# A change to a kernel

A Trainium2 kernel in Tile. Each change is traced through the code before it is run; then its result is given, and at the end why.

## The inputs

From the reference program:

~~~python
D_MODEL = 1024
BATCH = 1
SEQ = 1024
DEPTH = 1
HEAD_DIM = 64
GRID_W = 64
NA_HEADS = 8
NA_KH_MAX = 8
NA_KW = 16
NA_QCB = NA_KW
NA_SPAN = 2 * NA_KW
SW_HEADS = 8
SW_KV_HEADS = 2
SW_WINDOW = 128
SW_BLOCK = 128
T5_BUCKETS = 32
T5_MAX_DIST = 128
FFN_HIDDEN = -(-8 * D_MODEL // (3 * 256)) * 256
A_W = NA_HEADS * HEAD_DIM
B_QW = SW_HEADS * HEAD_DIM
B_KVW = SW_KV_HEADS * HEAD_DIM
IN_WIDTHS = [A_W, A_W, A_W, B_QW, B_KVW, B_KVW, D_MODEL, D_MODEL]
IN_WIDTH = sum(IN_WIDTHS)
IN_SPLITS = list(np.cumsum(IN_WIDTHS)[:-1])
RMS_EPS = 1e-6
NEG_INF = -1e30
kernel_name = "hybrid_natten_swa_gated_encoder_block"
_drawn_inputs = setup_inputs
def setup_inputs(seed: int = 0) -> dict:
    key = jax.random.key(seed)
    ks = jax.random.split(key, 18)
    f32 = jnp.float32
    def w(k, shape, fan_in):
        return jax.random.normal(k, shape, f32) * fan_in ** -0.5
    def gain(k, shape):
        return 1.0 + 0.05 * jax.random.normal(k, shape, f32)
    return {
        "x": jax.random.normal(ks[0], (BATCH, SEQ, D_MODEL), f32),
        "norm_mix": gain(ks[1], (DEPTH, D_MODEL)),
        "w_in": w(ks[2], (DEPTH, D_MODEL, IN_WIDTH), D_MODEL),
        "q_norm_a": gain(ks[3], (DEPTH, HEAD_DIM)),
        "k_norm_a": gain(ks[4], (DEPTH, HEAD_DIM)),
        "rpb_a": 0.1 * jax.random.normal(ks[5], (DEPTH, 2 * NA_KH_MAX - 1, 2 * NA_KW - 1, NA_HEADS), f32),
        "q_norm_b": gain(ks[6], (DEPTH, HEAD_DIM)),
        "k_norm_b": gain(ks[7], (DEPTH, HEAD_DIM)),
        "sink_b": 1.0 + 0.5 * jax.random.normal(ks[8], (DEPTH, SW_HEADS), f32),
        "t5_table": 0.1 * jax.random.normal(ks[9], (T5_BUCKETS, SW_HEADS), f32),
        "w_branch_a": w(ks[10], (DEPTH, A_W, D_MODEL), A_W),
        "w_branch_b": w(ks[11], (DEPTH, B_QW, D_MODEL), B_QW),
        "w_out": w(ks[12], (DEPTH, D_MODEL, D_MODEL), D_MODEL),
        "norm_ffn": gain(ks[13], (DEPTH, D_MODEL)),
        "w_gate": w(ks[14], (DEPTH, D_MODEL, FFN_HIDDEN), D_MODEL),
        "w_up": w(ks[15], (DEPTH, D_MODEL, FFN_HIDDEN), D_MODEL),
        "w_down": w(ks[16], (DEPTH, FFN_HIDDEN, D_MODEL), FFN_HIDDEN),
    }
def setup_inputs(seed=0):
    import zlib
    import numpy as np
    out = dict(_drawn_inputs(seed))
    spreads = {}
    factors = {'norm_mix': 5.489,
     'q_norm_a': 8.0,
     'k_norm_a': 8.0,
     'rpb_a': 6.878,
     'q_norm_b': 8.0,
     'k_norm_b': 8.0,
     'sink_b': 8.0,
     't5_table': 8.0,
     'norm_ffn': 6.508}
    for name, (base, spread) in spreads.items():
        noise = np.random.default_rng([zlib.crc32(name.encode()), seed]).standard_normal(out[name].shape)
        drawn = base * np.exp(spread * noise) if base else spread * noise
        out[name] = __import__('jax').numpy.asarray(drawn.astype(out[name].dtype))
    for name, factor in factors.items():
        out[name] = (out[name] * factor).astype(out[name].dtype)
    return out
~~~

## The kernel

This version passes the check below. Parts that the changes do not touch are left out, as marked.

~~~python
from contextlib import ExitStack
import numpy as np
import concourse.bass as bass
import concourse.tile as tile
from concourse import mybir
from concourse.masks import make_identity
from concourse._compat import with_exitstack
F32 = mybir.dt.float32
F32R = mybir.dt.float32r
AF = mybir.ActivationFunctionType
ALU = mybir.AluOpType
AX = mybir.AxisListType
T = 1024
D = 1024
FFN = 2816
HD = 64
NEG = -1e30
EPS = 1e-6
@with_exitstack
def block_kernel(ctx, tc, x, xt, small, w_in, rpb, t5, w_ba, w_bb, w_out, w_gate, w_up, w_down,
                 onehot, swmask, namask, out):
    nc = tc.nc
    P = 128
    cst = ctx.enter_context(tc.tile_pool(name="cst", bufs=1))
    big = ctx.enter_context(tc.tile_pool(name="big", bufs=1))
    wp = ctx.enter_context(tc.tile_pool(name="wp", bufs=1))
    psp = ctx.enter_context(tc.tile_pool(name="psp", bufs=1, space=bass.MemoryType.PSUM))
    drp = ctx.enter_context(tc.tile_pool(name="drp", bufs=1, space=bass.MemoryType.DRAM))
    ctx.enter_context(tc.manual_schedule(engines={mybir.EngineType.PE}))
    BANKS = {"pj": 3, "s": 2, "t": 2, "o": 1}
    RING = ("pj", "pj", "s", "s", "t", "t", "pj", "o")
    def bank(tag, name):
        return psp.tile([P, 512], F32, tag=tag, name=name, bufs=BANKS[tag])
    def f(ap):
        return ap.bitcast(F32)
    def split(hi, lo, src, eng=None):
        nc.scalar.copy(hi, src)
        (eng or nc.vector).tensor_tensor(lo, src, f(hi), ALU.subtract)
    NWU = 8
    def w_hi(name):
        return wp.tile([P, 512], F32R, tag="whi", name=name + "h", bufs=NWU)
    def w_lo(name):
        return wp.tile([P, 512], F32R, tag="wlo", name=name + "l", bufs=NWU)
    def w_stage(name):
        return wp.tile([P, 1024], F32, tag="wst", name=name + "s", bufs=2)
    def slot_u(nm, dt=F32):
        return big.tile([P, T], dt, tag="U", name=nm, bufs=8)
    def slot_v(nm, dt=F32):
        return big.tile([P, T], dt, tag="V", name=nm, bufs=8)
    def feature_tiles(nm):
        return (big.tile([P, 8, T], F32R, tag="Lh", name=nm + "h", bufs=1),
                big.tile([P, 8, T], F32R, tag="Ll", name=nm + "l", bufs=1))
    def half_cols(h):
        return slice(h * 512, h * 512 + 512)
    def tok(t):
        return slice(t * P, (t + 1) * P)
    ident = cst.tile([P, P], F32, name="ident")
    make_identity(nc, ident)
    mhalf = cst.tile([P, 8], F32, name="mhalf")
    nc.gpsimd.memset(mhalf, -0.5)
    cols = cst.tile([P, 28], F32, name="cols")
    gmix = cols[:, 0:8]
    gq = {"a": cols[:, 8:9], "b": cols[:, 10:11]}
    gk = {"a": cols[:, 9:10], "b": cols[:, 11:12]}
    nsink = cols[:, 12:20]
    gffn = cols[:, 20:28]
    def rsqrt_mean(dst, ss, n, width):
        nc.gpsimd.tensor_scalar(dst, ss, 1.0 / n, EPS, op0=ALU.mult, op1=ALU.add)
        nc.gpsimd.tensor_tensor(dst, dst, mhalf[:, :width], ALU.pow)
    hTh, hTl = feature_tiles("hT")
    xts = [(slot_u if i < 4 else slot_v)(f"x{i}") for i in range(8)]
    def load_x(i):
        nc.sync.dma_start(xts[i], x[tok(i), :])
    def norm_x(i):
        ss = cst.tile([P, 2], F32, tag="ss", name=f"ssm{i}", bufs=2)
        rs = cst.tile([P, 1], F32, tag="rs", name=f"rsm{i}", bufs=2)
        junk = slot_u(f"junk{i}")
        if i == 0:
            a, b = half_cols(0), half_cols(1)
            nc.scalar.activation(junk[:, a], xts[i][:, a], AF.Square, accum_out=ss[:, 0:1])
            nc.vector.tensor_tensor_reduce(junk[:, b], xts[i][:, b], xts[i][:, b], 1.0, 0.0,
                                           ALU.mult, ALU.add, ss[:, 1:2])
            nc.gpsimd.tensor_tensor(rs, ss[:, 0:1], ss[:, 1:2], ALU.add)
            rsqrt_mean(rs, rs, D, 1)
        else:
            nc.scalar.activation(junk, xts[i], AF.Square, accum_out=ss[:, 0:1])
            rsqrt_mean(rs, ss[:, 0:1], D, 1)
        nc.vector.tensor_scalar_mul(xts[i], xts[i], rs)
    def put_features(k, c, tp):
        nc.scalar.activation(hTh[:, k, c], tp, AF.Copy, scale=gmix[:, k:k + 1])
        nc.vector.scalar_tensor_tensor(hTl[:, k, c], tp, gmix[:, k:k + 1], f(hTh[:, k, c]),
                                       op0=ALU.mult, op1=ALU.subtract)
    def load_small():
        nc.sync.dma_start(cols, small)
        nc.vector.tensor_scalar_mul(nsink, nsink, -1.0)
        for b in "ab":
            nc.vector.tensor_scalar_mul(gq[b], gq[b], HD ** -0.5)
    def features(p):
        tps = [bank("st"[b // 2], f"tp{p}_{b}") for b in range(4)]
        for j in range(2):
            for k in range(8):
                nc.tensor.transpose(tps[k % 4][:, tok(2 * (k // 4) + j)], xts[2 * p + j][:, tok(k)], ident)
        for k in range(8):
            put_features(k, slice(p * 256, p * 256 + 256), tps[k % 4][:, (k // 4) * 256:(k // 4) * 256 + 256])
    warm = cst.tile([P, 1], F32, name="warm")
    nc.scalar.activation(warm, mhalf[:, 0:1], AF.Exp)
    load_x(0)
    load_x(1)
    load_small()
    o_dram = drp.tile([8 * P, T], F32, name="o_dram")
    swe = drp.tile([8, 512], F32, name="swe")
    nae = drp.tile([64, 744], F32, name="nae")
    vnat = drp.tile([2 * T, HD], F32, name="vnat")
    order = [("na", 0), ("sw", 0), ("na", 1), ("sw", 1), ("na", 2), ("na", 3)]
    def group_columns(kind, idx):
        if kind == "na":
            return ((128 * idx, 128), (512 + 128 * idx, 128), (1024 + 128 * idx, 128)), 2, 2
        return ((1536 + 256 * idx, 256), (2048 + 64 * idx, 64), (2176 + 64 * idx, 64)), 4, 1
    class GroupWeights:
        def __init__(self, gi, spare=()):
            self.gi, self.spare = gi, spare
            self.ranges = group_columns(*order[gi])[0]
            self.st, self.his, self.los = [], [], []
        def load(self, u):
            st = (self.spare[u - 2] if self.spare and u > 1 else w_stage(f"wg{self.gi}_{u}"))[:, :768]
            st = st.rearrange("p (k c) -> p k c", k=2)
            c0 = 0
            for off, w in self.ranges:
                nc.sync.dma_start(st[:, :, c0:c0 + w],
                                  w_in[0, u * 256:(u + 1) * 256, off:off + w].rearrange("(k p) c -> p k c", p=P))
                c0 += w
            self.st.append(st)
        def split(self, k):
            hi, lo = w_hi(f"wg{self.gi}_{k}"), w_lo(f"wg{self.gi}_{k}")
            split(hi[:, :384], lo[:, :384], self.st[k // 2][:, k % 2, :], nc.gpsimd if k % 2 and self.gi > 1 else nc.vector)
            self.his.append(hi)
            self.los.append(lo)
        def all(self):
            for u in range(4):
                self.load(u)
                self.split(2 * u)
                self.split(2 * u + 1)
            return self
    groups = {}
    ready = set()
    att = {}
    def pop(pending):
        if pending:
            pending.pop(0)()
            if len(pending) == 1:
                pending.pop(0)()
    def projection(gi, weights, pending, after=None):
        kind, idx = order[gi]
        ap = att["pool"]
        b = "a" if kind == "na" else "b"
        _, nq, nk = group_columns(kind, idx)
        nh, nqk = nq + nk, (nq + nk) * HD
        his, los = weights.his, weights.los
# ... lines 159 to 161 left out
        k1 = [slot_v(f"k1{gi}_{j}", F32R) for j in range(nk)]
        k2 = [slot_v(f"k2{gi}_{j}", F32R) for j in range(nk)]
        groups[gi] = (q, k1, k2, v)
        qns, late_v = [], []
        def layout(s0):
            sw = kind == "sw"
            def spot(tp, rows, j):
                return tp[rows, :].rearrange("p (r s c) -> p s r c", s=4, r=16)[:, j] if sw else tp[rows, tok(j)]
            def rows16(z):
                return z.rearrange("p (r x) -> p r x", r=16) if sw else z
            def put(z, rows):
                if not sw:
                    return z[rows, s0 * P:(s0 + 4) * P]
                return z[rows, :].rearrange("p (r h x) -> p r h x", r=16, h=2)[:, :, s0 // 4, :]
            def put_both(z, own, oth, src, g):
                nc.scalar.activation(put(z, own), rows16(src), AF.Copy, scale=g)
                nc.vector.scalar_tensor_tensor(put(z, oth), rows16(src), g, f(put(z, own)),
                                               op0=ALU.mult, op1=ALU.subtract)
            def pair(p_):
                tq = bank("pj", f"tq{gi}_{s0}_{p_}")
                for j in range(4):
                    nc.tensor.transpose(spot(tq, slice(0, P), j), qns[s0 + j][:, tok(p_)], ident)
                for e in range(2):
                    own, oth = slice(e * HD, e * HD + HD), slice(HD - e * HD, 2 * HD - e * HD)
                    put_both(q[2 * p_ + e], own, oth, tq[own, :], gq[b][own, :])
            def keys():
                tk = bank("pj" if gi else "o", f"tk{gi}_{s0}")
                for j in range(4):
                    nc.tensor.transpose(spot(tk, slice(0, nk * HD), j), qns[s0 + j][:, nq * HD:nqk], ident)
                for e in range(nk):
                    own, oth = slice(e * HD, e * HD + HD), slice(HD - e * HD, 2 * HD - e * HD)
                    put_both(k1[e], own, oth, tk[own, :], gk[b][own, :])
                    for c in ([slice(0, T)] if s0 and kind == "sw" else
                              [slice(s0 * P, s0 * P + 512)] if kind == "na" else []):
                        nc.sync.dma_start(f(k2[e][oth, c]), f(k1[e][own, c]))
                        nc.sync.dma_start(f(k2[e][own, c]), f(k1[e][oth, c]))
            def done():
                if s0 == 4:
                    if late_v:
                        split(v[0][:, :, 0, :], v[0][:, :, 1, :], late_v.pop())
                    ready.add(gi)
            return [keys] + [lambda p_=p_: pair(p_) for p_ in range(nq // 2)] + [done]
        for t in range(8):
            ps = bank("pj", f"pj{gi}_{t}")
            for k in range(8):
                lh, ll = hTh[:, k, tok(t)], hTl[:, k, tok(t)]
                nc.tensor.matmul(ps[:, :384], lh, his[k][:, :384], start=(k == 0), stop=False)
                nc.tensor.matmul(ps[:, :384], lh, los[k][:, :384], start=False, stop=False)
                nc.tensor.matmul(ps[:, :384], ll, his[k][:, :384], start=False, stop=(k == 7))
                if (t % 4, k) in ((0, 6), (1, 3), (2, 1)):
                    pop(pending)
                if after and t == 6 and k in (3, 7):
                    after.load(k // 4)
                if after and t == 7 and k:
                    after.split(k - 1)
                    if k in (2, 4):
                        after.load(k // 2 + 1)
                yield 0.489
            ss = ap.tile([P, 8], F32, tag="ss", name=f"ss{gi}_{t}", bufs=2)
            qn = ap.tile([P, 320], F32, tag="qn", name=f"qn{gi}_{t}", bufs=5)
            nc.scalar.activation(qn[:, :nqk], ps[:, :nqk], AF.Square)
            nc.vector.tensor_reduce(ss[:, :nh], qn[:, :nqk].rearrange("p (h e) -> p h e", e=HD),
                                    axis=AX.X, op=ALU.add)
            rsqrt_mean(ss[:, :nh], ss[:, :nh], HD, nh)
            if kind == "na":
                for j in range(nk):
                    split(v[j][:, t, 0, :], v[j][:, t, 1, :], ps[:, nqk + j * HD:nqk + j * HD + HD])
            else:
                vs = ap.tile([P, HD], F32, tag="vs", name=f"vs{gi}_{t}", bufs=2)
                nc.scalar.copy(vs, ps[:, nqk:384])
                dst = vnat[idx * T + t * 8:idx * T + t * 8 + 1, :]
                nc.sync.dma_start(bass.AP(dst.tensor, dst.offset, [[64 * HD, 16], [HD, 8], [1, HD]]), vs)
                if t == 7:
                    vr = slot_v(f"vr{gi}")[:, :512].rearrange("p (b e) -> p b e", e=HD)
                    nc.sync.dma_start(vr, vnat[idx * T:(idx + 1) * T, :].rearrange("(b p) e -> p b e", p=P))
                    late_v.append(vr)
            nc.vector.tensor_mul(qn[:, :nqk].rearrange("p (h e) -> p h e", e=HD),
                                 ps[:, :nqk].rearrange("p (h e) -> p h e", e=HD),
                                 ss[:, :nh].unsqueeze(2).to_broadcast([P, nh, HD]))
            qns.append(qn)
            if after and t == 7:
                after.split(7)
            if t % 4 == 3:
                pending += layout(t - 3)
    def load_units(nm, src, n):
        st = w_stage(nm).rearrange("p (k c) -> p k c", c=P)
        nc.sync.dma_start(st[:, :n, :], src.rearrange("(k p) c -> p k c", p=P))
        blocks = []
        for u in range(n // 4):
            hi, lo = w_hi(f"{nm}_{u}"), w_lo(f"{nm}_{u}")
            split(hi, lo, st[:, 4 * u:4 * u + 4, :].rearrange("p k c -> p (k c)"))
            blocks += [(hi[:, tok(kk)], lo[:, tok(kk)]) for kk in range(4)]
        return blocks
    def product(ps, blocks, mh, ml, c):
        n = len(blocks)
        for k, (wh, wl) in enumerate(blocks):
            nc.tensor.matmul(ps, wh, mh[k][:, c], start=(k == 0), stop=False)
            nc.tensor.matmul(ps, wh, ml[k][:, c], start=False, stop=False)
            nc.tensor.matmul(ps, wl, mh[k][:, c], start=False, stop=(k == n - 1))
            yield 0.648
    def run(gen):
        for _ in gen:
            pass
    hTh_k, hTl_k = [hTh[:, k] for k in range(8)], [hTl[:, k] for k in range(8)]
    def gate_weights(br, d):
        off = (2304, 3328)[br] + d * P
        return load_units(f"wg{br}{d}", w_in[0, :, off:off + P], 8)
    early = {}
    o_rows = {}
    def load_o(r):
        o_rows[r] = slot_u(f"oTh{r}", F32R), slot_v(f"oTl{r}", F32R)
        st = w_stage(f"ol{r}")
        nc.sync.dma_start(st, o_dram[tok(r), :])
        split(*o_rows[r], st)
    def filler(pending):
        for gi in range(1, len(order)):
# ... lines 278 to 281 left out
        for d, br in ((0, 1), (1, 1), (0, 0)):
            wg_next = None
            for half in range(2):
# ... lines 285 to 287 left out
                for k, cost in enumerate(product(pg, wg, hTh_k, hTl_k, half_cols(half))):
                    if (half, k) in ((0, 6), (1, 3), (2, 1)):
                        pop(pending)
                    yield cost
                if br:
                    raw = wp.tile([P, 512], F32, tag=("whi", "wlo")[half], name=f"graw{d}_{half}", bufs=NWU)
                    (nc.vector.tensor_copy if half else nc.scalar.copy)(raw, pg)
                    early[d, br, half] = raw
            wg = wg_next
    pending = []
    w0_stage = [slot_u("wst2"), slot_u("wst3")]
    weights = {gi: GroupWeights(gi, w0_stage if gi == 0 else ()) for gi in range(len(order))}
    norm_x(0)
    norm_x(1)
    idle = bank("o", "idle")
    for i in range(26):
        nc.tensor.transpose(idle[:, tok(i % 4)], ident, ident)
    features(0)
    for u in range(2):
        weights[0].load(u)
    load_x(2)
    for u in range(2, 4):
        weights[0].load(u)
    for k in range(8):
        weights[0].split(k)
    for i in range(3, 8):
        load_x(i)
    with tc.tile_pool(name="at", bufs=1) as ap:
        att["pool"] = ap
        first = projection(0, weights[0], pending, weights[1])
        for i, _ in enumerate(first):
            if i in (7, 23, 39):
                norm_x((i + 9) // 8)
                norm_x((i + 17) // 8)
            if i in (13, 28, 44):
                features((i + 4) // 16)
            if i == 30:
                for h in range(8):
                    src = rpb[h:h + 1, :, :]
                    nc.sync.dma_start(nae[8 * h:8 * h + 8, :].rearrange("p (a b) -> p a b", b=24),
                                      bass.AP(src.tensor, src.offset, [[1, 8], [31, 31], [1, 24]]))
        anti = ap.tile([P, P], F32, name="anti")
        nc.gpsimd.memset(anti, 0.0)
        nc.gpsimd.affine_select(out=anti, in_=anti, compare_op=ALU.not_equal, fill=1.0,
                                base=-(P - 1), pattern=[[1, P]], channel_multiplier=1)
        def window_table():
            oh = ap.tile([P, 512], F32, tag="bias", name="oh", bufs=2)
            swm = ap.tile([P, 512], F32, tag="bias", name="swm", bufs=2)
            t5s = ap.tile([P, 8], F32, name="t5s")
            nc.scalar.dma_start(oh[:32, :], onehot)
            nc.scalar.dma_start(swm[:8, :], swmask)
            nc.scalar.dma_start(t5s[:32, :], t5)
            pe = bank("t", "pswe")
            nc.tensor.matmul(pe[:8, :], t5s[:32, :8], oh[:32, :], start=True, stop=True)
            nc.vector.tensor_add(swm[:8, :], pe[:8, :], swm[:8, :])
            nc.sync.dma_start(swe, swm[:8, :])
        window_table()
        def bias_table(kind, h):
            raw = ap.tile([P, 384], F32, tag="braw", name=f"br{kind}{h}", bufs=1)
            if kind == "na":
                src, steps = nae[8 * h:8 * h + 1, 0:384], [[24, 16], [744, 8], [1, 384]]
            else:
                src, steps = swe[h:h + 1, 0:384], [[1, P], [1, 384]]
            nc.sync.dma_start(raw, bass.AP(src.tensor, src.offset, steps))
            bt = ap.tile([P, 768], F32, tag="bias", name=f"b{kind}{h}", bufs=2)
            if kind == "na":
                nc.sync.dma_start(bt, namask)
            pb = bank("t", f"pb{kind}{h}")
            nc.tensor.matmul(pb[:, :384], anti, raw, start=True, stop=True)
            if kind == "sw":
                nc.vector.tensor_copy(bt[:, :384], pb[:, :384])
                return lambda qb: bt[:, 128:384] if qb == 0 else (bt[:, 0:256] if qb == 7 else bt[:, 0:384])
            v = pb[:, :384].rearrange("p (a d b) -> p d a b", a=16, d=3)
            for o in (0, 384):
                nc.vector.tensor_add(
                    bt[:, o:o + 384].rearrange("p (d a b) -> p d a b", d=3, a=16), v,
                    bt[:, o:o + 384].rearrange("p (d a b) -> p d a b", d=3, a=16))
            return lambda qb: bt[:, 512:768] if qb == 0 else (bt[:, 384:640] if qb == 7 else bt[:, 0:384])
        heads = []
        for gi, (kind, idx) in enumerate(order):
# ... lines 368 to 371 left out
        def scores(hd, qb):
# ... lines 373 to 381 left out
            E = ap.tile([P, 388], F32, tag="E", name="E" + nm_, bufs=5)
            nm = ap.tile([P, 2], F32, tag="nm", name="nm" + nm_, bufs=5)
            sw = hd["kind"] == "sw"
            sk = nsink[:, hd["h"]:hd["h"] + 1]
            nc.vector.tensor_tensor_reduce(E[:, :n], s[:, :n], hd["bias"](qb), -1.0, sk if sw else 1e30,
                                           ALU.add, ALU.min, nm[:, 0:1])
# ... lines 388 to 395 left out
        def flip(hd, kb):
# ... lines 397 to 399 left out
            tp = bank("t", "tp" + nm_)
            for j, qq in enumerate(range(q0, q1 + 1)):
                ko = (kb - max(0, qq - 1)) * P
                nc.tensor.transpose(tp[:, tok(j)], hd["E"][qq][:, ko:ko + P], ident)
            ph = ap.tile([P, 384], F32R, tag="ph", name="ph" + nm_, bufs=4)
            pl = ap.tile([P, 384], F32R, tag="pl", name="pl" + nm_, bufs=4)
            split(ph[:, :n], pl[:, :n], tp[:, :n])
            hd["P"][kb] = (ph, pl)
        def store_half(hd, half):
            gi, e = hd["gi"], hd["hl"] % 2
            pair = (gi, hd["hl"] // 2)
            if pair not in of_tiles:
                of_tiles[pair] = ap.tile([P, T], F32, tag="of", name=f"of{gi}_{hd['hl']}", bufs=1)
            of = of_tiles[pair]
            own, oth = slice(e * HD, e * HD + HD), slice(HD - e * HD, 2 * HD - e * HD)
            O = hd["O"][half]
            if hd["kind"] == "na":
                dst, sh = of[own, half_cols(half)], lambda z: z
            else:
                dst = of[own, :].rearrange("p (s r c) -> p r s c", r=16, s=8)[:, 8 * half:8 * half + 8]
                sh = lambda z: z.rearrange("p (r s c) -> p r s c", r=8, s=8)
            nc.scalar.copy(dst, sh(O[oth, :]))
            nc.vector.tensor_add(dst, sh(O[own, :]), dst)
            if e == 1 and half == 1:
                row = ((0 if hd["kind"] == "na" else 4) + hd["h"] // 2) * P
                nc.sync.dma_start(o_dram[row:row + P, :], of)
# ... lines 426 to 444 left out
        done_chunks = [0.0, 0]
        def fill(target):
            done_chunks[0] = max(done_chunks[0], target)
            while done_chunks[1] < done_chunks[0]:
                if next(fill_it, None) is None:
                    done_chunks[1] = 1 << 30
                done_chunks[1] += 1
        steps = [(hd, qb) for hd in heads for qb in range(8)]
        n = len(steps)
        blocks = [(hd, kb) for hd in heads for kb in range(8)]
        LT, LP = 3, 5
# ... lines 456 to 460 left out
        for gi, (kind, _) in enumerate(order):
# ... lines 462 to 487 left out
    ypool = yp.enter_context(tc.tile_pool(name="yp", bufs=1))
    yT = ypool.tile([P, 8, T], F32, name="yT")
    sgs = {}
    def load_branch(d, br):
        return load_units(f"wb{br}{d}", (w_ba, w_bb)[br][0, :, tok(d)], 4)
    def gate(d, br):
        done = (d, br, 0) in early
        wg = None if done else gate_weights(br, d)
        for half in range(2):
            if not done:
                pg = bank(("pj", "s")[1 - br], f"pg{d}_{br}_{half}")
                run(product(pg, wg, hTh_k, hTl_k, half_cols(half)))
            else:
                pg = early[d, br, half]
            sg = ypool.tile([P, 512], F32, tag="sg", name=f"sg{d}_{br}_{half}", bufs=3)
            nc.scalar.activation(sg, pg, AF.Sigmoid)
            sgs[d, br, half] = sg
    def branch(d, br, halves=(0, 1)):
        if (d, br) not in branch_weights:
            branch_weights[d, br] = load_branch(d, br)
        wbr = branch_weights[d, br]
        oh_, ol_ = ([o_rows[4 * br + j][z] for j in range(4)] for z in range(2))
        for half in halves:
            c = half_cols(half)
            pb = bank("s" if (d, br) == (1, 1) else ("t", "t", "o", "pj")[2 - 2 * br + half], f"pb{d}_{br}_{half}")
            run(product(pb, wbr, oh_, ol_, c))
            sg = sgs.pop((d, br, half))
            if br == 1:
                nc.vector.tensor_mul(yT[:, d, c], pb, sg)
            else:
                nc.vector.tensor_mul(sg, pb, sg)
                nc.gpsimd.tensor_add(yT[:, d, c], yT[:, d, c], sg)
# ... lines 520 to 530 left out
        for br in (1, 0):
# ... lines 532 to 536 left out
        for half in range(2) if d == 7 else ((0, 1),):
# ... lines 538 to 543 left out
    x1_dram = drp.tile([D, T], F32, name="x1_dram")
    u_dram = drp.tile([77 * P, 512], F32, name="u_dram")
    x1 = [slot_v(f"x1_{m}") for m in range(8)]
    for m in range(8):
        nc.scalar.dma_start(x1[m], xt[tok(m), :])
    yh_k, yl_k = [yh[:, k] for k in range(8)], [yl[:, k] for k in range(8)]
    hp = ctx.enter_context(tc.tile_pool(name="hp", bufs=1))
    ones = hp.tile([P, P], F32, name="ones")
    nc.gpsimd.memset(ones, 1.0)
    rsb = [hp.tile([P, 512], F32, name=f"rsb{h}") for h in range(2)]
    LO, HI = half_cols(0), half_cols(1)
    sums = []
    def scratch(nm):
        return hp.tile([P, 512], F32, tag="S", name=nm, bufs=8)
    def scratch2(nm):
        return hp.tile([P, 1024], F32, tag="e4", name=nm, bufs=6)
    def w_stage2(nm):
        return hp.tile([P, 1024], F32, tag="wf", name=nm, bufs=2)
    def halves(z):
        return z[:, LO], z[:, HI]
    def ffn_norm(half, ss):
        for j in range(4):
            nc.tensor.matmul(ss[:, j:j + 1], sums[half][:, tok(j)], ones[:, 0:1], start=True, stop=True)
        rs = hp.tile([P, 4], F32, tag="rs", name=f"rs{half}", bufs=2)
        nc.vector.tensor_scalar(rs, ss[:, 0:4], 1.0 / D, EPS, op0=ALU.mult, op1=ALU.add)
        nc.gpsimd.tensor_tensor(rs, rs, mhalf[:, 0:4], ALU.pow)
        dg = scratch(f"dg{half}")
        for j in range(4):
            nc.vector.tensor_scalar_mul(dg[:, tok(j)], ident, rs[:, j:j + 1])
        return dg
    def spread_norm(half, dg, rb):
        for j in range(4):
            nc.tensor.matmul(rb[:, tok(j)], ones, dg[:, tok(j)], start=True, stop=True)
        nc.scalar.copy(rsb[half], rb)
# ... lines 578 to 580 left out
    def token_sums(j):
        b11, b12 = halves(x1[j])
        b21, b22 = halves(x1[j + 4])
        ta, tb = scratch2(f"ta{j}"), scratch2(f"tb{j}")
        t1, t2 = halves(ta)
        t3, t4 = halves(tb)
        nc.vector.tensor_tensor(t1, b12, b11, ALU.subtract)
        nc.vector.tensor_tensor(t2, b22, t1, ALU.subtract)
        nc.vector.tensor_tensor(t3, b22, b12, ALU.subtract)
        nc.vector.tensor_tensor(t4, b21, t2, ALU.subtract)
        return {6: t2, 7: t3, 5: t1, 3: b22, 4: t4}
# ... lines 592 to 594 left out
    for half in range(2):
# ... lines 596 to 621 left out
    fh = big.tile([P, 8, T], F32R, tag="Lh", name="mvh", bufs=1)
    fl = big.tile([P, 8, T], F32R, tag="Ll", name="mvl", bufs=1)
# ... lines 624 to 628 left out
    NF = FFN // P
    ORDER = (1, 5, 6, 2, 7, 3, 4)
# ... lines 631 to 635 left out
    class Seven:
        def __init__(self, nm, a, n):
            self.nm, self.n, self.w = nm, n, {}
            self.banks = sets[turn[0] % 2]
            turn[0] += 1
            (a11, a12), (a21, a22) = a
            s = [None] + [scratch(f"s{i}{nm}")[:, :n * P].rearrange("p (j c) -> p j c", c=P) for i in range(1, 5)]
            nc.vector.tensor_tensor(s[1], a21, a22, ALU.add)
            nc.vector.tensor_tensor(s[2], s[1], a11, ALU.subtract)
            nc.vector.tensor_tensor(s[3], a11, a21, ALU.subtract)
            nc.vector.tensor_tensor(s[4], a12, s[2], ALU.subtract)
            self.src = {1: a11, 2: a12, 3: s[4], 4: a22, 5: s[1], 6: s[2], 7: s[3]}
        def weights(self, p):
            hi, lo = w_hi(f"{self.nm}_{p}"), w_lo(f"{self.nm}_{p}")
            split(*(z[:, :self.n * P].rearrange("p (j c) -> p j c", c=P) for z in (hi, lo)), self.src[p])
            return hi, lo
# ... lines 652 to 663 left out
    def gate_up(i):
        st, st2 = w_stage(f"wg{i}_"), w_stage2(f"wu{i}_")
        for t, w in ((st, w_gate), (st2, w_up)):
            nc.sync.dma_start(t.rearrange("p (k c) -> p k c", c=P),
                              w[0, :, tok(i)].rearrange("(k p) c -> p k c", p=P))
        return Seven(f"f{i}", [[z.rearrange("p (j c) -> p j c", c=P) for z in halves(t)] for t in (st, st2)], 4)
    def gated(dst, src, half):
        nc.vector.tensor_mul(dst, src, rsb[half])
        nc.scalar.activation(dst, dst, AF.Silu)
        nc.vector.tensor_mul(dst, dst, rsb[half])
# ... lines 674 to 710 left out
    def in_turn(*gens):
        gens = list(gens)
        while gens:
            gens = [g for g in gens if next(g, gens) is not gens]
# ... lines 715 to 757 left out
def _shape_constants():
# ... lines 759 to 763 left out
    onehot = np.zeros((32, 512), np.float32)
    onehot[bucket, i] = 1.0
    swmask = np.zeros((8, 512), np.float32)
# ... lines 767 to 771 left out
    tiles = []
    for s, edge in ((3, False), (3, True)):
        win = np.clip(8 * s + c - 8, 0, 48)
        for d in (-1, 0, 1):
            col = 8 * (s + d) + c
            ok = rows_ok & (((col[None, :] >= win[:, None]) & (col[None, :] < win[:, None] + 16)) | edge)
            tiles.append(np.where(ok, 0.0, NEG).astype(np.float32))
    return onehot, swmask, np.ascontiguousarray(np.concatenate(tiles, axis=1))
_INS = ["x", "xt", "small", "w_in", "rpb_a", "t5_table", "w_branch_a", "w_branch_b", "w_out",
        "w_gate", "w_up", "w_down"]
def _small(inputs):
    parts = [np.asarray(inputs["norm_mix"])[0].reshape(8, 128).T]
    for name in ("q_norm_a", "k_norm_a", "q_norm_b", "k_norm_b"):
        parts.append(np.tile(np.asarray(inputs[name])[0], 2)[:, None])
    parts.append(np.broadcast_to(np.asarray(inputs["sink_b"]), (128, 8)))
    parts.append(np.asarray(inputs["norm_ffn"])[0].reshape(8, 128).T)
    return np.concatenate(parts, axis=1)
def kernel(**inputs):
# ... lines 790 to 793 left out
    def add(name, a):
        a = np.ascontiguousarray(a)
        arrays[f"in_{name}_dram"] = a
        args.append(nc.dram_tensor(f"in_{name}_dram", a.shape, mybir.dt.from_np(a.dtype), kind="ExternalInput").ap())
    for name in _INS:
        a = _small(inputs) if name == "small" else np.asarray(inputs["x" if name == "xt" else name])
        if name in ("x", "xt"):
            a = a[0].reshape(16, 8, 8, D).transpose(1, 0, 2, 3).reshape(T, D)
        if name == "xt":
            a = a.T
        if name == "rpb_a":
            padded = np.zeros((8, 31, 31), a.dtype)
            padded[:, 8:23, :] = a[0].transpose(2, 0, 1)
            a = padded
        add(name, a)
    for name, a in zip(("onehot", "swmask", "namask"), _shape_constants()):
        add(name, a)
    args.append(nc.dram_tensor("out_0_dram", (D, T), F32, kind="ExternalOutput").ap())
# ... lines 812 to 817 left out
~~~

## The check

Each version is built for the chip and then run in the instruction-level simulator with its race detector on. The run must end, and the outputs must be finite and agree with the reference within bounds. A version can fail by a data race, a semaphore race, a deadlock, NaN or inf, wrong values, a read of memory that it has not written, or a refusal by the build. The simulator fills memory that was never written with NaN and refuses most reads of bytes that still belong to an earlier tile. Tile gives a tile its slot at its first write; tiles of one tag take their slots in the order in which the code first writes them, while other ready work may be reordered; a deadlock over slots is found when the kernel is built.

## Change 1, to the kernel above

~~~diff
--- before.py
+++ after.py
@@ -17,7 +17,7 @@
 NEG = -1e30
 EPS = 1e-6
 @with_exitstack
-def block_kernel(ctx, tc, x, xt, small, w_in, rpb, t5, w_ba, w_bb, w_out, w_gate, w_up, w_down,
+def block_kernel(ctx, tc, xt, small, w_in, rpb, t5, w_ba, w_bb, w_out, w_gate, w_up, w_down,
                  onehot, swmask, namask, out):
     nc = tc.nc
     P = 128
@@ -67,46 +67,53 @@
     def rsqrt_mean(dst, ss, n, width):
         nc.gpsimd.tensor_scalar(dst, ss, 1.0 / n, EPS, op0=ALU.mult, op1=ALU.add)
         nc.gpsimd.tensor_tensor(dst, dst, mhalf[:, :width], ALU.pow)
+    ones = cst.tile([P, P], F32, name="ones")
+    nc.gpsimd.memset(ones, 1.0)
     hTh, hTl = feature_tiles("hT")
-    xts = [(slot_u if i < 4 else slot_v)(f"x{i}") for i in range(8)]
-    def load_x(i):
-        nc.sync.dma_start(xts[i], x[tok(i), :])
-    def norm_x(i):
-        ss = cst.tile([P, 2], F32, tag="ss", name=f"ssm{i}", bufs=2)
-        rs = cst.tile([P, 1], F32, tag="rs", name=f"rsm{i}", bufs=2)
-        junk = slot_u(f"junk{i}")
-        if i == 0:
-            a, b = half_cols(0), half_cols(1)
-            nc.scalar.activation(junk[:, a], xts[i][:, a], AF.Square, accum_out=ss[:, 0:1])
-            nc.vector.tensor_tensor_reduce(junk[:, b], xts[i][:, b], xts[i][:, b], 1.0, 0.0,
-                                           ALU.mult, ALU.add, ss[:, 1:2])
-            nc.gpsimd.tensor_tensor(rs, ss[:, 0:1], ss[:, 1:2], ALU.add)
-            rsqrt_mean(rs, rs, D, 1)
+    xts = [[(slot_v if c else slot_u)(f"x{c}_{j}").rearrange("p (k t) -> p k t", k=2) for j in range(4)]
+           for c in range(2)]
+    both_squares = slot_v("squares")
+    rows_rs = cst.tile([P, 8], F32, name="rows_rs")
+    rows_eps = cst.tile([P, 8], F32, name="rows_eps")
+    wide_rs = [cst.tile([P, 512], F32, name=f"wide_rs{c}") for c in range(2)]
+    def load_x(c, j, kk=None):
+        r = slice(256 * j, 256 * j + 256) if kk is None else tok(2 * j + kk)
+        dst = xts[c][j] if kk is None else xts[c][j][:, kk:kk + 1, :]
+        nc.sync.dma_start(dst, xt[r, half_cols(c)].rearrange("(k p) t -> p k t", p=P))
+    def feature(k, c):
+        x, s = xts[c][k // 2][:, k % 2, :], half_cols(c)
+        nc.scalar.activation(hTh[:, k, s], x, AF.Copy, scale=gmix[:, k:k + 1])
+        nc.vector.scalar_tensor_tensor(hTl[:, k, s], x, gmix[:, k:k + 1], f(hTh[:, k, s]),
+                                       op0=ALU.mult, op1=ALU.subtract)
+        if k == 0:
+            nc.scalar.activation(both_squares[:, s], x, AF.Square)
         else:
-            nc.scalar.activation(junk, xts[i], AF.Square, accum_out=ss[:, 0:1])
-            rsqrt_mean(rs, ss[:, 0:1], D, 1)
-        nc.vector.tensor_scalar_mul(xts[i], xts[i], rs)
-    def put_features(k, c, tp):
-        nc.scalar.activation(hTh[:, k, c], tp, AF.Copy, scale=gmix[:, k:k + 1])
-        nc.vector.scalar_tensor_tensor(hTl[:, k, c], tp, gmix[:, k:k + 1], f(hTh[:, k, c]),
-                                       op0=ALU.mult, op1=ALU.subtract)
+            if k % 2:
+                feature.junk = slot_u(f"junk{c}_{k}")
+            sq = feature.junk[:, half_cols(k % 2)]
+            nc.scalar.activation(sq, x, AF.Square)
+            nc.vector.tensor_add(both_squares[:, s], both_squares[:, s], sq)
+    def row_norm(c, ps):
+        d = slice(4 * c, 4 * c + 4)
+        for j in range(4):
+            nc.tensor.matmul(ps[:, j:j + 1], both_squares[:, tok(4 * c + j)], ones[:, 0:1], start=True, stop=True,
+                             skip_group_check=True)
+        nc.vector.tensor_scalar(rows_rs[:, d], ps, 1.0 / D, EPS, op0=ALU.mult, op1=ALU.add)
+        nc.vector.tensor_scalar(rows_eps[:, d], rows_rs[:, d], EPS, 1.0, op0=ALU.mult, op1=ALU.mult)
+        nc.gpsimd.tensor_tensor(rows_rs[:, d], rows_rs[:, d], mhalf[:, 0:4], ALU.pow)
+    def wide_norm(c, ps):
+        nc.tensor.matmul(ps, ones, both_squares[:, half_cols(c)], start=True, stop=True)
+        nc.vector.tensor_scalar(wide_rs[c], ps, 1.0 / D, EPS, op0=ALU.mult, op1=ALU.add)
+        nc.gpsimd.tensor_tensor(wide_rs[c], wide_rs[c], mhalf[:, 0:1].to_broadcast([P, 512]), ALU.pow)
     def load_small():
-        nc.sync.dma_start(cols, small)
+        nc.scalar.dma_start(cols, small)
         nc.vector.tensor_scalar_mul(nsink, nsink, -1.0)
         for b in "ab":
             nc.vector.tensor_scalar_mul(gq[b], gq[b], HD ** -0.5)
-    def features(p):
-        tps = [bank("st"[b // 2], f"tp{p}_{b}") for b in range(4)]
-        for j in range(2):
-            for k in range(8):
-                nc.tensor.transpose(tps[k % 4][:, tok(2 * (k // 4) + j)], xts[2 * p + j][:, tok(k)], ident)
-        for k in range(8):
-            put_features(k, slice(p * 256, p * 256 + 256), tps[k % 4][:, (k // 4) * 256:(k // 4) * 256 + 256])
     warm = cst.tile([P, 1], F32, name="warm")
     nc.scalar.activation(warm, mhalf[:, 0:1], AF.Exp)
-    load_x(0)
-    load_x(1)
     load_small()
+    load_x(0, 0, 0)
     o_dram = drp.tile([8 * P, T], F32, name="o_dram")
     swe = drp.tile([8, 512], F32, name="swe")
     nae = drp.tile([64, 744], F32, name="nae")
@@ -165,6 +172,17 @@
         qns, late_v = [], []
         def layout(s0):
             sw = kind == "sw"
+            def rev_put(z, own, oth, src, g):
+                if sw:
+                    def to(z, rows):
+                        return z[rows, :].rearrange("p (b r h x) -> p b r h x", b=8, r=2, h=2)[:, :, :, 1 - s0 // 4, :]
+                    src = src.rearrange("p (b r x) -> p b r x", b=8, r=2)[:, :, ::-1, ::-1]
+                else:
+                    def to(z, rows):
+                        return z[rows, s0 * P:(s0 + 4) * P].rearrange("p (b x) -> p b x", b=4)
+                    src = src.rearrange("p (b x) -> p b x", b=4)[:, :, ::-1]
+                nc.scalar.activation(to(z, own), src, AF.Copy, scale=g)
+                nc.vector.scalar_tensor_tensor(to(z, oth), src, g, f(to(z, own)), op0=ALU.mult, op1=ALU.subtract)
             def spot(tp, rows, j):
                 return tp[rows, :].rearrange("p (r s c) -> p s r c", s=4, r=16)[:, j] if sw else tp[rows, tok(j)]
             def rows16(z):
@@ -183,7 +201,7 @@
                     nc.tensor.transpose(spot(tq, slice(0, P), j), qns[s0 + j][:, tok(p_)], ident)
                 for e in range(2):
                     own, oth = slice(e * HD, e * HD + HD), slice(HD - e * HD, 2 * HD - e * HD)
-                    put_both(q[2 * p_ + e], own, oth, tq[own, :], gq[b][own, :])
+                    rev_put(q[2 * p_ + e], own, oth, tq[own, :], gq[b][own, :])
             def keys():
                 tk = bank("pj" if gi else "o", f"tk{gi}_{s0}")
                 for j in range(4):
@@ -201,34 +219,29 @@
                         split(v[0][:, :, 0, :], v[0][:, :, 1, :], late_v.pop())
                     ready.add(gi)
             return [keys] + [lambda p_=p_: pair(p_) for p_ in range(nq // 2)] + [done]
-        for t in range(8):
-            ps = bank("pj", f"pj{gi}_{t}")
-            for k in range(8):
-                lh, ll = hTh[:, k, tok(t)], hTl[:, k, tok(t)]
-                nc.tensor.matmul(ps[:, :384], lh, his[k][:, :384], start=(k == 0), stop=False)
-                nc.tensor.matmul(ps[:, :384], lh, los[k][:, :384], start=False, stop=False)
-                nc.tensor.matmul(ps[:, :384], ll, his[k][:, :384], start=False, stop=(k == 7))
-                if (t % 4, k) in ((0, 6), (1, 3), (2, 1)):
-                    pop(pending)
-                if after and t == 6 and k in (3, 7):
-                    after.load(k // 4)
-                if after and t == 7 and k:
-                    after.split(k - 1)
-                    if k in (2, 4):
-                        after.load(k // 2 + 1)
-                yield 0.489
+        def multiply(ps, t, k):
+            lh, ll = hTh[:, k, tok(t)], hTl[:, k, tok(t)]
+            nc.tensor.matmul(ps[:, :384], lh, his[k][:, :384], start=(k == 0), stop=False)
+            nc.tensor.matmul(ps[:, :384], lh, los[k][:, :384], start=False, stop=False)
+            nc.tensor.matmul(ps[:, :384], ll, his[k][:, :384], start=False, stop=(k == 7))
+        def finish(ps, t):
+            rs, eps = rows_rs[:, t:t + 1], rows_eps[:, t:t + 1]
             ss = ap.tile([P, 8], F32, tag="ss", name=f"ss{gi}_{t}", bufs=2)
             qn = ap.tile([P, 320], F32, tag="qn", name=f"qn{gi}_{t}", bufs=5)
             nc.scalar.activation(qn[:, :nqk], ps[:, :nqk], AF.Square)
             nc.vector.tensor_reduce(ss[:, :nh], qn[:, :nqk].rearrange("p (h e) -> p h e", e=HD),
                                     axis=AX.X, op=ALU.add)
-            rsqrt_mean(ss[:, :nh], ss[:, :nh], HD, nh)
+            nc.gpsimd.tensor_scalar(ss[:, :nh], ss[:, :nh], 1.0 / HD, eps, op0=ALU.mult, op1=ALU.add)
+            nc.gpsimd.tensor_tensor(ss[:, :nh], ss[:, :nh], mhalf[:, :nh], ALU.pow)
             if kind == "na":
                 for j in range(nk):
-                    split(v[j][:, t, 0, :], v[j][:, t, 1, :], ps[:, nqk + j * HD:nqk + j * HD + HD])
+                    src = ps[:, nqk + j * HD:nqk + j * HD + HD]
+                    nc.scalar.activation(v[j][:, t, 0, :], src, AF.Copy, scale=rs)
+                    nc.vector.scalar_tensor_tensor(v[j][:, t, 1, :], src, rs, f(v[j][:, t, 0, :]),
+                                                   op0=ALU.mult, op1=ALU.subtract)
             else:
                 vs = ap.tile([P, HD], F32, tag="vs", name=f"vs{gi}_{t}", bufs=2)
-                nc.scalar.copy(vs, ps[:, nqk:384])
+                nc.scalar.activation(vs, ps[:, nqk:384], AF.Copy, scale=rs)
                 dst = vnat[idx * T + t * 8:idx * T + t * 8 + 1, :]
                 nc.sync.dma_start(bass.AP(dst.tensor, dst.offset, [[64 * HD, 16], [HD, 8], [1, HD]]), vs)
                 if t == 7:
@@ -239,10 +252,54 @@
                                  ps[:, :nqk].rearrange("p (h e) -> p h e", e=HD),
                                  ss[:, :nh].unsqueeze(2).to_broadcast([P, nh, HD]))
             qns.append(qn)
+            return layout(t - 3) if t % 4 == 3 else []
+        if gi == 0:
+            late = None
+            for c in range(2):
+                banks = [bank(*z) for z in ((("pj", "pj0_0"), ("pj", "pj0_1"), ("pj", "pj0_2"), ("o", "pj0_3")),
+                                            (("s", "pj0_4"), ("s", "pj0_5"), ("t", "pj0_6"), ("t", "pj0_7")))[c]]
+                for k in range(8):
+                    for j in range(4):
+                        multiply(banks[j], 4 * c + j, k)
+                        yield 0.489
+                        if late and k * 4 + j == 2:
+                            row_norm(0, late[0][:, 384:388])
+                            for t, ps in enumerate(late):
+                                pending += finish(ps, t)
+                        if late and (k, j) in ((4, 0), (5, 1), (6, 2)):
+                            pop(pending)
+                    if c:
+                        if k in (4, 5, 6, 7):
+                            after.load(k - 4)
+                            after.split(k - 4)
+                late = banks
+            for k in range(4, 8):
+                after.split(k)
+            first_end.append(lambda: [pending.extend(finish(ps, 4 + j)) for j, ps in enumerate(late)])
+            first_end.append(late)
+            return
+        for t in range(8):
+            ps = bank("pj", f"pj{gi}_{t}")
+            for k in range(8):
+                multiply(ps, t, k)
+                if (t % 4, k) in ((0, 6), (1, 3), (2, 1)):
+                    pop(pending)
+                if after and t == 6 and k in (3, 7):
+                    after.load(k // 4)
+                if after and t == 7 and k:
+                    after.split(k - 1)
+                    if k in (2, 4):
+                        after.load(k // 2 + 1)
+                if gi == 1 and t == 0 and k == 0:
+                    row_norm(1, first_end[1][0][:, 384:388])
+                    first_end[0]()
+                if gi == 1 and t < 2 and k == 7:
+                    wide_norm(t, bank("pj", f"wide{t}"))
+                yield 0.489
+            pending += finish(ps, t)
             if after and t == 7:
                 after.split(7)
-            if t % 4 == 3:
-                pending += layout(t - 3)
+    first_end = []
     def load_units(nm, src, n):
         st = w_stage(nm).rearrange("p (k c) -> p k c", c=P)
         nc.sync.dma_start(st[:, :n, :], src.rearrange("(k p) c -> p k c", p=P))
@@ -266,7 +323,7 @@
     def gate_weights(br, d):
         off = (2304, 3328)[br] + d * P
         return load_units(f"wg{br}{d}", w_in[0, :, off:off + P], 8)
-    early = {}
+    early, scaled = {}, set()
     o_rows = {}
     def load_o(r):
         o_rows[r] = slot_u(f"oTh{r}", F32R), slot_v(f"oTl{r}", F32R)
@@ -291,45 +348,39 @@
                     yield cost
                 if br:
                     raw = wp.tile([P, 512], F32, tag=("whi", "wlo")[half], name=f"graw{d}_{half}", bufs=NWU)
-                    (nc.vector.tensor_copy if half else nc.scalar.copy)(raw, pg)
+                    nc.vector.tensor_mul(raw, pg, wide_rs[half])
                     early[d, br, half] = raw
+                    scaled.add((d, br, half))
             wg = wg_next
     pending = []
     w0_stage = [slot_u("wst2"), slot_u("wst3")]
     weights = {gi: GroupWeights(gi, w0_stage if gi == 0 else ()) for gi in range(len(order))}
-    norm_x(0)
-    norm_x(1)
     idle = bank("o", "idle")
     for i in range(26):
         nc.tensor.transpose(idle[:, tok(i % 4)], ident, ident)
-    features(0)
-    for u in range(2):
-        weights[0].load(u)
-    load_x(2)
-    for u in range(2, 4):
-        weights[0].load(u)
+    weights[0].load(0)
+    load_x(0, 0, 1)
+    load_x(0, 1)
+    weights[0].load(1)
+    load_x(0, 2)
+    weights[0].load(2)
+    load_x(0, 3)
+    weights[0].load(3)
+    for j in range(4):
+        load_x(1, j)
     for k in range(8):
         weights[0].split(k)
-    for i in range(3, 8):
-        load_x(i)
+        feature(k, 0)
+    for k in range(8):
+        feature(k, 1)
     with tc.tile_pool(name="at", bufs=1) as ap:
         att["pool"] = ap
-        first = projection(0, weights[0], pending, weights[1])
-        for i, _ in enumerate(first):
-            if i in (7, 23, 39):
-                norm_x((i + 9) // 8)
-                norm_x((i + 17) // 8)
-            if i in (13, 28, 44):
-                features((i + 4) // 16)
+        for i, _ in enumerate(projection(0, weights[0], pending, weights[1])):
             if i == 30:
                 for h in range(8):
                     src = rpb[h:h + 1, :, :]
                     nc.sync.dma_start(nae[8 * h:8 * h + 8, :].rearrange("p (a b) -> p a b", b=24),
                                       bass.AP(src.tensor, src.offset, [[1, 8], [31, 31], [1, 24]]))
-        anti = ap.tile([P, P], F32, name="anti")
-        nc.gpsimd.memset(anti, 0.0)
-        nc.gpsimd.affine_select(out=anti, in_=anti, compare_op=ALU.not_equal, fill=1.0,
-                                base=-(P - 1), pattern=[[1, P]], channel_multiplier=1)
         def window_table():
             oh = ap.tile([P, 512], F32, tag="bias", name="oh", bufs=2)
             swm = ap.tile([P, 512], F32, tag="bias", name="swm", bufs=2)
@@ -343,21 +394,16 @@
             nc.sync.dma_start(swe, swm[:8, :])
         window_table()
         def bias_table(kind, h):
+            bt = ap.tile([P, 768], F32, tag="bias", name=f"b{kind}{h}", bufs=2)
+            if kind == "sw":
+                src = swe[h:h + 1, 0:384]
+                nc.sync.dma_start(bt[:, :384], bass.AP(src.tensor, src.offset, [[1, P], [1, 384]]))
+                return lambda qb: bt[:, 128:384] if qb == 0 else (bt[:, 0:256] if qb == 7 else bt[:, 0:384])
             raw = ap.tile([P, 384], F32, tag="braw", name=f"br{kind}{h}", bufs=1)
-            if kind == "na":
-                src, steps = nae[8 * h:8 * h + 1, 0:384], [[24, 16], [744, 8], [1, 384]]
-            else:
-                src, steps = swe[h:h + 1, 0:384], [[1, P], [1, 384]]
-            nc.sync.dma_start(raw, bass.AP(src.tensor, src.offset, steps))
-            bt = ap.tile([P, 768], F32, tag="bias", name=f"b{kind}{h}", bufs=2)
-            if kind == "na":
-                nc.sync.dma_start(bt, namask)
-            pb = bank("t", f"pb{kind}{h}")
-            nc.tensor.matmul(pb[:, :384], anti, raw, start=True, stop=True)
-            if kind == "sw":
-                nc.vector.tensor_copy(bt[:, :384], pb[:, :384])
-                return lambda qb: bt[:, 128:384] if qb == 0 else (bt[:, 0:256] if qb == 7 else bt[:, 0:384])
-            v = pb[:, :384].rearrange("p (a d b) -> p d a b", a=16, d=3)
+            src = nae[8 * h:8 * h + 1, 0:384]
+            nc.sync.dma_start(raw, bass.AP(src.tensor, src.offset, [[24, 16], [744, 8], [1, 384]]))
+            nc.sync.dma_start(bt, namask)
+            v = raw.rearrange("p (a d b) -> p d a b", a=16, d=3)
             for o in (0, 384):
                 nc.vector.tensor_add(
                     bt[:, o:o + 384].rearrange("p (d a b) -> p d a b", d=3, a=16), v,
@@ -403,7 +449,8 @@
                 nc.tensor.transpose(tp[:, tok(j)], hd["E"][qq][:, ko:ko + P], ident)
             ph = ap.tile([P, 384], F32R, tag="ph", name="ph" + nm_, bufs=4)
             pl = ap.tile([P, 384], F32R, tag="pl", name="pl" + nm_, bufs=4)
-            split(ph[:, :n], pl[:, :n], tp[:, :n])
+            split(*(z[:, :n].rearrange("p (j i) -> p j i", i=P) for z in (ph, pl)),
+                  tp[:, :n].rearrange("p (j i) -> p j i", i=P)[:, :, ::-1])
             hd["P"][kb] = (ph, pl)
         def store_half(hd, half):
             gi, e = hd["gi"], hd["hl"] % 2
@@ -500,7 +547,11 @@
             else:
                 pg = early[d, br, half]
             sg = ypool.tile([P, 512], F32, tag="sg", name=f"sg{d}_{br}_{half}", bufs=3)
-            nc.scalar.activation(sg, pg, AF.Sigmoid)
+            if (d, br, half) in scaled:
+                nc.scalar.activation(sg, pg, AF.Sigmoid)
+            else:
+                nc.vector.tensor_mul(sg, pg, wide_rs[half])
+                nc.scalar.activation(sg, sg, AF.Sigmoid)
             sgs[d, br, half] = sg
     def branch(d, br, halves=(0, 1)):
         if (d, br) not in branch_weights:
@@ -548,9 +599,7 @@
         nc.scalar.dma_start(x1[m], xt[tok(m), :])
     yh_k, yl_k = [yh[:, k] for k in range(8)], [yl[:, k] for k in range(8)]
     hp = ctx.enter_context(tc.tile_pool(name="hp", bufs=1))
-    ones = hp.tile([P, P], F32, name="ones")
-    nc.gpsimd.memset(ones, 1.0)
-    rsb = [hp.tile([P, 512], F32, name=f"rsb{h}") for h in range(2)]
+    rsb = wide_rs
     LO, HI = half_cols(0), half_cols(1)
     sums = []
     def scratch(nm):
@@ -776,8 +825,8 @@
             col = 8 * (s + d) + c
             ok = rows_ok & (((col[None, :] >= win[:, None]) & (col[None, :] < win[:, None] + 16)) | edge)
             tiles.append(np.where(ok, 0.0, NEG).astype(np.float32))
-    return onehot, swmask, np.ascontiguousarray(np.concatenate(tiles, axis=1))
-_INS = ["x", "xt", "small", "w_in", "rpb_a", "t5_table", "w_branch_a", "w_branch_b", "w_out",
+    return onehot, swmask, np.ascontiguousarray(np.concatenate(tiles, axis=1)[::-1])
+_INS = ["xt", "small", "w_in", "rpb_a", "t5_table", "w_branch_a", "w_branch_b", "w_out",
         "w_gate", "w_up", "w_down"]
 def _small(inputs):
     parts = [np.asarray(inputs["norm_mix"])[0].reshape(8, 128).T]
@@ -797,10 +846,8 @@
         args.append(nc.dram_tensor(f"in_{name}_dram", a.shape, mybir.dt.from_np(a.dtype), kind="ExternalInput").ap())
     for name in _INS:
         a = _small(inputs) if name == "small" else np.asarray(inputs["x" if name == "xt" else name])
-        if name in ("x", "xt"):
-            a = a[0].reshape(16, 8, 8, D).transpose(1, 0, 2, 3).reshape(T, D)
         if name == "xt":
-            a = a.T
+            a = a[0].reshape(16, 8, 8, D).transpose(1, 0, 2, 3).reshape(T, D).T
         if name == "rpb_a":
             padded = np.zeros((8, 31, 31), a.dtype)
             padded[:, 8:23, :] = a[0].transpose(2, 0, 1)
~~~

### Trace

1. Diff in order.
 - Signature, `_INS`, `kernel`: `x` goes; `xt` is reshaped and transposed once.
 - Head: `ones`, `rows_rs`, `rows_eps`, `wide_rs` in `cst`; `xts` become four U and four V tiles [P, 2, 512]; `both_squares` takes a V slot; `feature`, `row_norm`, `wide_norm` replace `norm_x`, `features`.
 - `layout`: `rev_put` writes q reversed inside each block of 128.
 - `projection`: `multiply`/`finish`; group 0 runs as two passes of four banks (pj, pj, pj, o; then s, s, t, t); its second half is finished inside group 1.
 - Filler and `gate`: multiply by `wide_rs`. Startup loads are reordered.
 - `anti` and the "t" bank `pb` go from `bias_table`; `flip` reads reversed; `namask` rows are reversed; `rsb = wide_rs`.

2. Algebra of the deferred norm. hT now holds x·gmix without the row factor r, where r = (ms+EPS)^-0.5. The old head norm was r·q/sqrt(r²·mean q² + EPS), equal to q/sqrt(mean q² + EPS·(ms+EPS)). `rows_eps` is computed from `rows_rs` before the `pow`, so it is EPS·(ms+EPS). V gets `scale=rs`. Gates get `wide_rs`, whose rows all hold r per token. This agrees.

3. Reversal. For sw, a block of 128 is (r 2, h 2, x 32); `rev_put` writes h index `1 - s0 // 4` from a source reversed in r and x, so position i receives 127-i. For na, each 128 is reversed directly. Score row p is therefore query 127-p. The sw bias formerly flipped `swe[p+j]` through `anti`; now it is read unflipped. For na, `raw` is unflipped and `namask` has `[::-1]` on rows. `flip` undoes it with `[:, :, ::-1]` per block. The hidden row work on E is not visible, but the printed pieces are consistent.

4. Does a read precede its writer at the start? k=0 writes `both_squares[:, s]`; k=1 makes `junk`, half 1; k=2 uses half 0 of the same tile; k=3 makes the next. Each half is written by Square before `tensor_add`. `load_x(0,0,0)` and `load_x(0,0,1)` fill both k-slices of the first tile. `wide_rs` is written in group 1, t=0 and t=1, before the gate fillers in that generator. Closed.

5. Slots of U and V. U: x0_0..3 and wst2, wst3 make 6; junk0_1 and junk0_3 make 8; junk0_5 needs a release, which x0_0 (last read at k=1) or junk0_1 (last read at k=2) gives from earlier code. V: x1_0..3 and squares make 5; x1 leaves after `feature(k, 1)`. Squares stays until `wide_norm(1)`. The lines allocating v are left out; no later instruction is seen holding x1. Nothing fails here.

6. Weight stage: at c=1, k=7, `after.load(3)` stands before `after.split(3)`. The two "wst" slots then hold units 2 and 1, and unit 1 ends only with split(3). Does that lock? split(3) needs `st[1]` and a whi/wlo slot (his[3] was last used at c=1, k=3), not load(3). Ready work may pass the waiting DMA, so it proceeds.

7. `row_norm(0, late[0][:, 384:388])`. The start flag clears bits over the bank of pj0_0, while that group ended at c=0, k=7. The Trainium skill's PSUM page states that only bits are cleared, not data, so columns 0:384 survive for `finish`. No accumulation is left open there. Closed.

8. Pops in group 0. After (0,2), pending is [keys, pair, done]. Pop at (4,0): keys, bank "o" (pj0_3 already finished by ACT/DVE). At (5,1): pair on a "pj" bank, then done. At (6,2): empty. Their inputs `qns` rest on `rows_eps[:, 0:4]`, which comes from the earlier `row_norm(0)`. PE order holds no cycle here.

9. Second half. Banks are `("s", "pj0_4"), ("s", "pj0_5"), ("t", "pj0_6"), ("t", "pj0_7")`. BANKS gives t: 2, so both "t" slots are held from c=1, k=0. Who releases them? The last readers of pj0_6 and pj0_7 are in `finish(ps, 6)` and `finish(ps, 7)`: the Square, the V reads and `tensor_mul`. These are queued by `first_end.append(lambda: ...)`, called at group 1, t == 0, k == 0, just after `row_norm(1, first_end[1][0][:, 384:388])`.

10. What runs on PE between? The loop over group 0's projection ends, then the unchanged `window_table()` runs immediately: `pe = bank("t", "pswe")`, then `nc.tensor.matmul(pe[:8, :], t5s[:32, :8], oh[:32, :], ...)`. This is a third "t" tile, so its first write needs pj0_6 or pj0_7 released. In the old code, "t" held only feature transposes drained by `put_features`, and no later PE work was needed.

11. Can pj0_6 be released without later PE work? `finish(ps, 6)` takes `rs = rows_rs[:, 6:7]` and `eps = rows_eps[:, 6:7]`. The V activation reading `ps` needs `rs`; the qn `tensor_mul` reading `ps` needs `ss`, which needs `eps`. Columns 4:8 are written only in `row_norm(1, ...)` from four PE matmuls, issued in the group 1 generator after a matmul of that group. The same holds for pj0_7.

12. Could PE run `row_norm(1)` before pswe? The code sets `tc.manual_schedule(engines={mybir.EngineType.PE})`, so PE keeps the written order. The filler starts groups at 1 and is defined as a generator; no printed line between the end of group 0 and `window_table()` advances it, and the left-out lines that could do so come after. So pswe precedes `row_norm(1)` on PE.

13. The cycle: the pswe matmul waits for a "t" slot; the slot waits for `finish(6)` or `finish(7)`; those wait for `rows_rs`/`rows_eps` columns 4:8; those wait for `row_norm(1)`'s matmuls; those stand behind pswe on PE. No DMA or ACT reordering breaks it.

14. Remaining operands. `wide_norm` and `row_norm` are fp32 matmuls into PSUM; GpSimd's `pow` and `tensor_scalar` touch only SBUF, while the operations reading `ps` are on vector or scalar, as the skill's PSUM access table requires. `ones` and the 512-column pair move from `hp` to `cst`, an early growth of about 4.5 KiB plus small columns, with `anti` removed; no sum can be formed from the printed lines.

15. Weighing: the arithmetic and reversals close; the slot cycle on tag "t" is met on every schedule that keeps PE order, and the build looks for such cycles. The forecast is a deadlock, found at build, with pswe's matmul unable to get its bank.

Verdict before the run: it deadlocks (chance of passing: 10 in 100).

### Result

The version deadlocked.

~~~text
DeadlockException: Deadlock detected!
Tile bna0_610 (needed by I-613, InstDMACopy from kernel.py::405) is waiting for a slot of tag 'bias' of pool 'at' (bufs=2); all of that tag's slots are held by oh_600, swm_601.
Tile brna1_856 (needed by I-857, InstDMACopy from kernel.py::404) is waiting for a slot of tag 'braw' of pool 'at' (bufs=1); all of that tag's slots are held by brna0_611.
Tile pswe_606 (needed by I-607, InstMatmult from kernel.py::392) is waiting for a slot of tag 't' of pool 'psp' (bufs=2); all of that tag's slots are held by pj0_6_381, pj0_7_382.
Tile wg2_0h_1141 (needed by I-1143, InstTensorCopy from kernel.py::37) is waiting for a slot of tag 'whi' of pool 'wp' (bufs=8); all of that tag's slots are held by wg1_0h_511, wg1_1h_540, wg1_2h_560, wg1_3h_580, wg1_4h_584, wg1_5h_588, wg1_6h_592, wg1_7h_596.
Tile wg2_2s_1152 (needed by I-1153, InstDMACopy from kernel.py::136) is waiting for a slot of tag 'wst' of pool 'wp' (bufs=2); all of that tag's slots are held by wg2_0s_1076, wg2_1s_1103.
If the tiles on a line above must be live at the same time, raise bufs= for their tag or give some of them another tag.
  line 859, in kernel: with tile.TileContext(nc, schedule_with_timeline_sim=True) as tc:
~~~

## Trying a fix

Steps 9 to 13 found it: pswe_606 (I-607) waits for tag 't', bufs=2, held by pj0_6_381 and pj0_7_382; the bias, braw, whi and wst lines follow from that. The repair can give pswe a bank of a tag drained before it; "pj" is one.

~~~diff
--- before.py
+++ after.py
@@ -389,5 +389,5 @@
             nc.scalar.dma_start(swm[:8, :], swmask)
             nc.scalar.dma_start(t5s[:32, :], t5)
-            pe = bank("t", "pswe")
+            pe = bank("pj", "pswe")
             nc.tensor.matmul(pe[:8, :], t5s[:32, :8], oh[:32, :], start=True, stop=True)
             nc.vector.tensor_add(swm[:8, :], pe[:8, :], swm[:8, :])
~~~

The earlier "pj" tiles, pj0_0 to pj0_2 and the first pair's tq, are read by ACT and DVE without later PE work, so pswe gets a bank and PE reaches row_norm(1). The bank total stays 8, and pj1_0, wide0 and wide1 still rotate over three slots. The left-out attention lines and the wide rewrite of the arithmetic leave some risk of a hidden second fault. Chance of passing: 83 in 100.

The patched version passed the check.

The run confirms that "t" was the only tag in the cycle, and that no second fault lay behind it for this check; the patched version was not run on a chip. The patch cures the fault for the check, keeps the whole change and adds no dependency beyond one more tile in the "pj" rotation. The tag "o" would likely serve too: its last tile there, the first keys' `tk`, is also drained without later PE work.

## Why change 1 failed

The deciding rule is that a tile whose tag's slots are all held waits at its first write until an earlier tile of its tag is released, which the message states; PE's order comes from `manual_schedule` in the code. Before the change, `put_features` drained every "t" tile ahead of `window_table()`, and group 0's banks were read inside its own loop, by a head norm that needs nothing from PE but the bank's own matmuls, so nothing waited on later PE matmuls.

On a chip. The build stops while the instructions are being ordered, so no program exists and nothing reaches a chip.

The trace in hindsight. Steps 9 to 13 decided it. Step 10's words that in the old code "t" held only feature transposes hold only up to pswe: `bias_table` and `flip` took `bank("t", ...)` later. Step 6's slot question at `after.load(3)` is settled by the patched version, which has the same lines. Steps 3 and 5 rested partly on left-out lines; the pass of the patched version settles both for this check.

To carry over. When a change defers the readers of a PSUM bank past later instructions on a manually ordered PE, check each PE write to the same tag in between for a slot that only a later PE instruction can free.
